# A change to a kernel

A Trainium2 kernel in raw Bass. Each change is traced through the code before it is run; then its result is given, and at the end why.

## The inputs

From the reference program:

~~~python
D_MODEL = 1024
BATCH = 1
SEQ = 512
DEPTH = 1
CHUNK = 64
POOL_WIDTH = D_MODEL // 2
POOL_GROUPS = 4
POOL_GROUP_DIM = POOL_WIDTH // POOL_GROUPS
POOL_WINDOWS = (2, 4, 8, 16)
CONV_WIDTH = D_MODEL // 2
CONV_K = 31
D_FF = 4 * D_MODEL
IN_COLS = POOL_WIDTH + 2 * CONV_WIDTH + 2 * D_MODEL
EPS = 1e-6
DEPTH_2 = 2
N_A_LAYERS = DEPTH_2 // 2
N_B_LAYERS = DEPTH_2 - N_A_LAYERS
A_HEADS = 8
A_DK = 128
A_DV = 128
A_CONV = 4
A_CHUNK = 64
A_QK = A_HEADS * A_DK
A_V = A_HEADS * A_DV
A_IN = 2 * A_QK + 2 * A_V + 2 * A_HEADS
B_HEADS = 16
B_KV_HEADS = 4
B_GROUP = B_HEADS // B_KV_HEADS
B_DH = 64
B_WINDOW = 128
B_BLOCK = 128
FFN_DIM = 2816
FFN_CONV = 3
_drawn_inputs = setup_inputs
def setup_inputs(seed=0):
    out = dict(first_inputs(seed))
    for name, value in second_inputs(seed + 1).items():
        if name != "x":
            out[name + "_2"] = value
    return out
def setup_inputs(seed=0):
    import zlib
    import numpy as np
    out = dict(_drawn_inputs(seed))
    spreads = {}
    factors = {'conv_ln_b': 5.376,
     'a_onorm_2': 3.128,
     'kv_norm_2': 4.917,
     'kv_b_2': 5.575,
     'b_norm_2': 8.0,
     'b_b_q_2': 8.0,
     'b_b_o_2': 14.699,
     'f_conv_b_2': 4.492,
     'b_sinks_2': 8.0}
    for name, (base, spread) in spreads.items():
        noise = np.random.default_rng([zlib.crc32(name.encode()), seed]).standard_normal(out[name].shape)
        drawn = base * np.exp(spread * noise) if base else spread * noise
        out[name] = __import__('jax').numpy.asarray(drawn.astype(out[name].dtype))
    for name, factor in factors.items():
        out[name] = (out[name] * factor).astype(out[name].dtype)
    return out
~~~

## The kernel

This version passes the check below. Parts that the changes do not touch are left out, as marked.

~~~python
from contextlib import ExitStack
import numpy as np
import concourse.bass as bass
from concourse import mybir
from concourse.alu_op_type import AluOpType as ALU
ACT = mybir.ActivationFunctionType
F32 = mybir.dt.float32
F32R = mybir.dt.float32r
P = 128
T = 512
NCH = T // P
HT = T // 2
D = 1024
KT = D // P
# ... lines 15 to 19 left out
SLOTS = 4
# ... lines 21 to 29 left out
U_MLP = U_WO + 8
U_DELTA = U_MLP + 64
U_AOUT = U_DELTA + 32
# ... lines 33 to 41 left out
for _name, _width in (
    ("mix_pre", KT), ("mix_post", KT), ("mlp_pre", KT), ("mlp_post", KT), ("a_norm", KT), ("kv_norm", KT),
# ... lines 44 to 61 left out
def build(nc, io):
    with ExitStack() as ctx:
# ... lines 64 to 67 left out
        POST = ("post0", "post1", "fin")
        so_far = {"one": 0, "sq": 0, "ss": 0, "hi": 0, "row": 0, "half": 0, "added": 0}
        for tag, squared, split in (("n0", 8, 8), ("ln", 4, 4), ("post0", 8, 0), ("n1", 8, 8), ("post1", 8, 0),
                                    ("na", 8, 8), ("nf0", 8, 8), ("kv", 8, 8), ("bn", 0, 8), ("n_f1", 8, 8),
# ... lines 72 to 81 left out
            so_far["R"] = NORMS[tag]["R"] + (tag in ("n0", "na", "nf0", "kv", "n_f1")) \
                + 2 * (tag in ("post0", "post1"))
        KINDS = {"hi": "hi", "lo": "hi", "sq": "sq", "ss": "ss", "sum": "one", "ms": "one", "rt": "one", "row": "row",
                 "R": "R", "half": "half", "added": "added"}
        FFN_STEPS = dict(half=2, pad=2, c0=44, tap=88, th=22, gate=22, prod=22, hi=22, lo=22)
# ... lines 87 to 93 left out
        def S(name):
            name = shared(name)[0]
            if name not in sems:
                sems[name] = ctx.enter_context(nc.semaphore(name))
            return sems[name]
        X = sb("X", KT * T)
        pairA = (sb("A_hi", KT * T, F32R), sb("A_lo", KT * T, F32R))
# ... lines 101 to 110 left out
        R = sb("R", T)
# ... lines 112 to 119 left out
        ps = [ctx.enter_context(nc.psum_tensor(f"ps{b}", [P, 512], F32)) for b in range(8)]
# ... lines 121 to 127 left out
        TW = (pw[0][:, 0:KT * 16], pw[1][:, 0:KT * 16])
# ... lines 129 to 158 left out
        def count(name, n):
            return n + CREDIT.get(name, 0) + shared(name)[1]
# ... lines 161 to 163 left out
        def rnd(base, i):
            assert base % SLOTS == 0
            return base // SLOTS + i
        def split_hi(act, r, s):
# ... lines 168 to 171 left out
        def split_lo(dve, r, s):
# ... lines 173 to 188 left out
        def ahead(eng, split, r, k):
            split(eng, r + (k + LEAD) // SLOTS, (k + LEAD) % SLOTS)
# ... lines 191 to 194 left out
        def blocks(pe, bank, s, pair, first, n, at=0, wait=None):
            for k in range(n):
# ... lines 197 to 199 left out
                hi, lo = tile(pair[0], first + k), tile(pair[1], first + k)
                pe.matmul(ps[bank][:], w_hi[:, c], hi, start=k == 0, stop=False)
                pe.matmul(ps[bank][:], w_hi[:, c], lo, start=False, stop=False)
                last = pe.matmul(ps[bank][:], w_lo[:, c], hi, start=False, stop=k == n - 1)
            return last
        def part_blocks(pe, bank, s, pair, first, end, total=KT, wait=None):
            for k in range(first, end):
# ... lines 207 to 209 left out
                hi, lo = tile(pair[0], k), tile(pair[1], k)
                pe.matmul(ps[bank][:], w_hi[:, c], hi, start=k == 0, stop=False)
                pe.matmul(ps[bank][:], w_hi[:, c], lo, start=False, stop=False)
                last = pe.matmul(ps[bank][:], w_lo[:, c], hi, start=False, stop=k == total - 1)
            return last
        def two_units(pe, r, pair, wait, late, n=KT):
# ... lines 216 to 222 left out
        def open_segment(pe, r, s, pair, first, end, wait, spare):
            if first == 0:
                pe.wait_ge(S(f"w_hi{s}"), count(f"w_hi{s}", r + 1))
                pe.wait_ge(S(f"w_lo{s}"), count(f"w_lo{s}", r + 1))
                if s < 2:
                    pe.wait_ge(S(f"evac{s + 2}"), count(f"evac{s + 2}", r))
            last = part_blocks(pe, open_bank(s, spare), s, pair, first, end, KT, wait)
            if end == KT:
                last.then_inc(S(f"unit_done{s}"), 1)
# ... lines 232 to 246 left out
        def open_row(pe, tag):
            pe.wait_ge(S(tag + "_rt"), count(tag + "_rt", 1))
            spread(pe, tok[:, NCH:2 * NCH], 3).then_inc(S(tag + "_row"), 1)
        def open_loaded(pe, r, pair, tag, spare):
            wait = pair_wait(tag)(pe)
            for q in range(4):
                for s in range(q):
# ... lines 254 to 256 left out
                    open_segment(pe, r, s, pair, 2 * q, 2 * q + 2, wait, spare)
# ... lines 258 to 261 left out
                elif q == 2:
                    open_segment(pe, r, q, pair, 0, 2 * q + 2, wait, spare)
            token_sums(pe, tag, KT, 2)
            open_segment(pe, r, 3, pair, 0, KT - 4, wait, spare)
            pe.wait_ge(S("cst_in"), count("cst_in", 16))
            open_row(pe, tag)
            open_segment(pe, r, 3, pair, KT - 4, KT, wait, spare)
        def open_by_tile(pe, r, pair, tag, spare):
# ... lines 270 to 277 left out
            token_sums(pe, tag, KT, 2)
            open_segment(pe, r, 3, pair, 0, KT, wait, spare)
        def open_late(pe, r, pair, tag, spare, late=2):
            wait = pair_wait(tag)(pe)
            for s in range(3):
                open_segment(pe, r, s, pair, 0, KT - late, wait, spare)
            token_sums(pe, tag, KT, 2)
            for s in range(3):
                open_segment(pe, r, s, pair, KT - late, KT, wait, spare)
            open_row(pe, tag)
            open_segment(pe, r, 3, pair, 0, KT, wait, spare)
# ... lines 289 to 293 left out
        def unit(pe, r, s, pair, n=KT, wait=None):
# ... lines 295 to 301 left out
        def first_norm_act(act):
# ... lines 303 to 305 left out
            for q in range(SLOTS):
# ... lines 307 to 315 left out
                else:
                    split_hi(act, 0, q)
# ... lines 318 to 320 left out
        def first_low_parts(dve):
            for q in range(SLOTS):
                for m in (2 * q, 2 * q + 1):
                    x_loaded(dve, m)
                    norm_lo(dve, "n0", "mix_pre", pairA, m)
                if q < 2:
                    for part, (ready, done) in enumerate((("early_hi", "early_lo"), (f"w_hi{q}", f"w_lo{q}"))):
                        dve.wait_ge(S(ready), count(ready, 1 if part else q + 1))
                        c = early_half(q, part)
                        nc.vector.tensor_tensor(w_lo[:, c], raw[:, c], w_hi[:, c].bitcast(F32), ALU.subtract)\
                            .then_inc(S(done), 1)
                else:
                    split_lo(dve, 0, q)
        def first_sum_squares(dve):
            for m in range(1, KT):
                dve.wait_ge(S("n0_sq"), count("n0_sq", m + 1))
                if m > 1:
# ... lines 338 to 344 stand in the diff
            for m in range(KT):
                if m == 0:
                    act.wait_ge(S(xtag), count(xtag, 1))
                    nc.scalar.activation(part_of(tile(pair[0], 0), 0), part_of(tile(X, 0), 0), ACT.Copy,
                                         scale=par_col(g, 0))
                    row_copy(0)
                    act.wait_ge(S(xtag), count(xtag, 3))
                    nc.scalar.activation(part_of(tile(pair[0], 0), 1), part_of(tile(X, 0), 1), ACT.Copy,
                                         scale=par_col(g, 0)).then_inc(S(tag + "_hi"), 1)
                    row_copy(1)
                else:
                    act.wait_ge(S(xtag), count(xtag, m + 3))
# ... lines 357 to 362 stand in the diff
            nc.scalar.activation(tile(SQ, m % 2), src, ACT.Square, scale=scale).then_inc(S(tag + "_sq"), 1)
        def part_of(ap, side):
            return ap[:, side * HT:(side + 1) * HT]
        def square_part(act, tag, side, src, scale=1.0):
            if side == 0:
                act.wait_ge(S(tag + "_ss"), count(tag + "_ss", KT - 3))
            nc.scalar.activation(part_of(tile(SQ, (KT - 1) % 2), side), src, ACT.Square, scale=scale)\
                .then_inc(S(tag + "_sq"), 1)
        def norm_lo(dve, tag, g, pair, m):
            dve.wait_ge(S(tag + "_hi"), count(tag + "_hi", m + 1))
            nc.vector.scalar_tensor_tensor(out=tile(pair[1], m), in0=tile(X, m), scalar=par_col(g, m),
                                           in1=tile(pair[0], m).bitcast(F32), op0=ALU.mult, op1=ALU.subtract)\
                .then_inc(S(tag + "_lo"), 1)
# ... lines 376 to 393 left out
        def token_sums(pe, tag, n, bank):
            pe.wait_ge(S(tag + "_ss"), count(tag + "_ss", n - 1))
            for c in range(NCH):
                last = pe.matmul(ps[bank][:, c:c + 1], SS[:, c * P:(c + 1) * P], ones[:, 0:1],
                                 start=c == 0, stop=c == NCH - 1)
            last.then_inc(S(tag + "_sum"), 1)
        def token_mean(dve, tag, bank, n):
            dve.wait_ge(S(tag + "_sum"), count(tag + "_sum", 1))
            nc.vector.tensor_scalar(tok[:, 0:NCH], ps[bank][:, 0:NCH], 1.0 / n, EPS, ALU.mult, ALU.add)\
                .then_inc(S(tag + "_ms"), 1)
        def token_mean_part(dve, tag, n, side):
            dve.wait_ge(S(tag + "_sum"), count(tag + "_sum", side + 1))
            c = slice(2 * side, 2 * side + 2)
            nc.vector.tensor_scalar(tok[:, c], ps[POST_BANKS[tag][1][side]][:, c], 1.0 / n, EPS, ALU.mult, ALU.add)\
                .then_inc(S(tag + "_ms"), 1)
        def token_rsqrt_parts(pool, tag):
            for side in range(2):
                pool.wait_ge(S(tag + "_ms"), count(tag + "_ms", side + 1))
                nc.gpsimd.tensor_tensor(tok[:, NCH + 2 * side:NCH + 2 * side + 2], tok[:, 2 * side:2 * side + 2],
                                        mhalf[:, 0:2], ALU.pow).then_inc(S(tag + "_rt"), 1)
        def token_rsqrt(pool, tag):
            pool.wait_ge(S(tag + "_ms"), count(tag + "_ms", 1))
            nc.gpsimd.tensor_tensor(tok[:, NCH:2 * NCH], tok[:, 0:NCH], mhalf[:, 0:NCH], ALU.pow)\
                .then_inc(S(tag + "_rt"), 1)
        def spread(pe, src, bank, chunks=range(NCH)):
# ... lines 419 to 421 left out
        def side_blocks(pe, bank, pair, side, first, end, n):
            s = SLOTS - 1
            for k in range(first, end):
                c = slice(s * 1024 + k * P, s * 1024 + (k + 1) * P)
                hi, lo = part_of(tile(pair[0], k), side), part_of(tile(pair[1], k), side)
                out = part_of(ps[bank[side]], side)
                pe.matmul(out, w_hi[:, c], hi, start=k == 0, stop=False)
                pe.matmul(out, w_hi[:, c], lo, start=False, stop=False)
                last = pe.matmul(out, w_lo[:, c], hi, start=False, stop=k == n - 1)
            return last
        POST_BANKS = {"post0": ((1, 6), (4, 2), (5, 7), 0), "post1": ((1, 6), (4, 2), (5, 7), 0),
                      "fin": ((5, 1), (2, 0), (3, 7), 6)}
        def last_unit(pe, pair, tag, n=KT):
# ... lines 435 to 442 left out
        def keep_warm(pe, n, bank=2):
            for _ in range(n):
                pe.matmul(ps[bank][:, 0:P], ones[:], ones[:], start=True, stop=True)
        def norm_pe(pe, tag):
# ... lines 447 to 449 left out
            keep_warm(pe, 2, idle)
            sums_last(pe, tag, sums[1], 1)
            keep_warm(pe, 4, idle)
            pe.wait_ge(S(tag + "_rt"), count(tag + "_rt", 2))
            spread(pe, tok[:, NCH:2 * NCH], rows[1], range(2, NCH)).then_inc(S(tag + "_row"), 1)
        def norm_row(act, tag, bank=2):
# ... lines 456 to 551 left out
        def delta_pe(pe, h, more):
            at = head_count(h)
            r = rnd(U_DELTA, h + 1)
# ... lines 555 to 704 left out
        def conv_c0(act, h, k):
            act.wait_ge(S(f"evac{k}"), count(f"evac{k}", rnd(U_DELTA, h) + 1))
            nc.scalar.activation(AC[k % 2], AU[k % 2][:, APAD:APAD + T], ACT.Copy,
                                 scale=half[:, bass.ds(8 + (k * 8 + h) * 4 + 3, 1)]).then_inc(S("d_c0"), 1)
        def conv_tanh(act, h, k):
# ... lines 710 to 712 left out
            else:
                act.wait_ge(S(f"evac{k}"), count(f"evac{k}", rnd(U_DELTA, h) + 1))
# ... lines 715 to 738 left out
        def delta_act(act, h, more):
            at = head_count(h)
            a = nc.scalar
            r = rnd(U_DELTA, h + 1)
# ... lines 743 to 753 left out
            ahead(act, split_hi, r, 0)
            ahead(act, split_hi, r, 1)
            for l in range(1, 6):
# ... lines 757 to 766 left out
                if more:
# ... lines 768 to 772 left out
                    elif l == 3:
                        ahead(act, split_hi, r, 2)
# ... lines 775 to 783 left out
            if more:
                ahead(act, split_hi, r, 3)
# ... lines 786 to 798 left out
        def conv_dve(dve, h, k, step, bank=None):
            at = head_count(h)
            v = nc.vector
            if step == 0:
                evacuate(dve, rnd(U_DELTA, h), k, AU[k % 2][:, APAD:APAD + T], 1.0, R[:], bank=bank)
# ... lines 804 to 832 left out
        def delta_dve(dve, h, more):
            at = head_count(h)
            v = nc.vector
            r = rnd(U_DELTA, h + 1)
# ... lines 837 to 972 left out
        def residual_act(act, base, tag, g, pair, end=False, opened=False, led=0):
            for i in range(2):
                for k in range(SLOTS):
                    m, r = 4 * i + k, rnd(base, i)
                    if opened and m < LEAD:
                        ahead(act, split_hi, r, k + LEAD)
                    elif led == 1:
                        if m < KT - 1 - LEAD * end:
                            ahead(act, split_hi, r, k + 1)
                    elif not (end and m >= KT - LEAD or opened and m < SLOTS or m < led):
                        ahead(act, split_hi, r, k)
# ... lines 984 to 994 left out
        def residual_dve(dve, base, tag, g, pair, bias=None, end=False, opened=False, led=0, banks=(0, 1, 0, 1)):
            for i in range(2):
                for k in range(SLOTS):
                    m, r = 4 * i + k, rnd(base, i)
                    if led != 1 and not (end and m >= KT - LEAD or opened and m < SLOTS or m < led):
                        ahead(dve, split_lo, r, k)
# ... lines 1001 to 1004 left out
                    if led == 1 and m < KT - 1 - LEAD * end:
                        ahead(dve, split_lo, r, k + 1)
                    if opened and m < LEAD:
                        ahead(dve, split_lo, r, k + LEAD)
# ... lines 1009 to 1029 left out
        def hidden_segment(pe, r, s, pair, first, end, n, wait=None, fresh=False):
# ... lines 1031 to 1068 left out
        def ffn_act(act, L, base, mid, ntag, next_tag, next_g, next_pair, end=False):
            t = f"f{L}"
            for up, down, first, n in ffn_bases(base):
                def one_round(i, begin):
                    for k in range(SLOTS):
                        r = rnd(up, i)
                        if begin and k == 0:
                            for ahead_k in range(SLOTS):
                                ahead(act, split_hi, r, ahead_k)
                            norm_row(act, ntag)
                            act.wait_ge(S(t + "_half"), count(t + "_half", 2))
                        if not begin and k % 2 == 0:
                            ahead(act, split_hi, r, k + 1)
# ... lines 1082 to 1091 left out
                        if side and (not begin or k == SLOTS - 1):
                            ahead(act, split_hi, r, k + 1)
# ... lines 1094 to 1101 left out
                if first + n < 22:
                    with act.Fori(0, 2) as i:
                        for k in range(SLOTS):
                            ahead(act, split_hi, rnd(down, i), k + 1)
                else:
                    residual_act(act, down, next_tag, next_g, next_pair, end, led=1)
        def ffn_dve(dve, L, base, mid, ntag, next_tag, next_g, next_pair, end=False):
# ... lines 1109 to 1116 left out
            for k in range(2):
                ahead(dve, split_lo, rnd(base, 0), k)
            token_mean(dve, ntag, 2, D)
            for k in range(2, SLOTS):
                ahead(dve, split_lo, rnd(base, 0), k)
            for up, down, first, n in ffn_bases(base):
                def one_round(i, begin):
                    for k in range(SLOTS):
# ... lines 1125 to 1131 left out
                        if not begin and side == 0:
                            ahead(dve, split_lo, r, k + 1)
# ... lines 1134 to 1146 left out
                        if side:
# ... lines 1148 to 1152 left out
                            if not begin or k == SLOTS - 1:
                                ahead(dve, split_lo, r, k + 1)
                hidden_rounds(dve, up, first, n, one_round)
                if first + n < 22:
                    with dve.Fori(0, 2) as i:
                        for k in range(SLOTS):
                            r = rnd(down, i)
                            ahead(dve, split_lo, r, k + 1)
# ... lines 1161 to 1193 left out
        def scores_pe(pe, t, n):
# ... lines 1195 to 1198 left out
            for b in (2 * n, 2 * n + 1):
                lo = max(b - 1, 0) * P
                size = P if b == 0 else 2 * P
                for e in range(2):
                    out = ps[SBANK[n][e]][:, (b % 2) * 256 + 256 - size:(b % 2) * 256 + 256]
                    last = pe.matmul(out, half_rows(QT[t % 2], e)[:, b * P:(b + 1) * P],
                                     half_rows(KA[t % 2], e)[:, lo:lo + size], start=True, stop=True)
# ... lines 1206 to 1295 left out
        def attention_act(act):
            a = nc.scalar
            for k in range(2):
                ahead(act, split_hi, rnd(U_KV, 0), k)
# ... lines 1300 to 1302 left out
            for k in range(2, SLOTS):
                ahead(act, split_hi, rnd(U_KV, 0), k)
# ... lines 1305 to 1318 left out
            def by_keys(t, e):
                if t > 1:
                    act.wait_ge(S("s_o"), count("s_o", t - 1))
                for n in range(2):
                    act.wait_ge(S("s_tr"), count("s_tr", 4 * t + 2 * e + n + 1))
                    lo = 0 if n else P
                    a.activation(PT[t % 2][e][:, n * T + lo:(n + 1) * T], ps[4 + n][:, lo:T], ACT.Copy)\
                        .then_inc(S("s_pt"), 1)
            for k in range(2):
                ahead(act, split_hi, rnd(U_Q, 0), k)
            for e in range(2):
                exps(0, e)
            for t in range(KT):
                ahead(act, split_hi, rnd(U_Q, (t + 2) // SLOTS), (t + 2) % SLOTS)
# ... lines 1333 to 1340 left out
        def attention_dve(dve):
            v = nc.vector
            for k in range(2):
                ahead(dve, split_lo, rnd(U_KV, 0), k)
            for m in range(4):
                norm_lo(dve, "bn", "b_norm", pairB, m)
            token_mean(dve, "kv", 2, D)
            for m in range(4, KT):
                norm_lo(dve, "bn", "b_norm", pairB, m)
            for k in range(2, SLOTS):
                ahead(dve, split_lo, rnd(U_KV, 0), k)
# ... lines 1352 to 1371 left out
            def scored(t, n):
# ... lines 1373 to 1375 left out
                lo = 0 if n else P
                for e in range(2):
                    v.scalar_tensor_tensor(out=SC[t % 2][e][:, n * T + lo:(n + 1) * T], in0=DD[:, lo:T],
                                           scalar=rowp[:, 32 + 2 * t + e:33 + 2 * t + e], in1=ps[SBANK[n][e]][:, lo:T],
# ... lines 1380 to 1422 left out
                if more:
                    scored(t + 1, 0)
                    scored(t + 1, 1)
                output_lo(t - 1)
                if more:
                    maxima(t + 1, 0)
                    maxima(t + 1, 1)
                    normalise(t + 1, 0)
                    if t + 2 < KT:
                        q_tile(t + 2)
                    normalise(t + 1, 1)
            output_lo(KT - 1)
            residual_dve(dve, U_BO, "n_f1", "f_norm1", pairB, bias="b_o", led=2, banks=(0, 1, 2, 3))
# ... lines 1436 to 1443 stand in the diff
                hi, lo = tile(pairA[0], k), tile(pairA[1], k)
                c = slice(k * 16, (k + 1) * 16)
# ... lines 1446 to 1465 stand in the diff
            for c in range(NCH):
                pe.matmul(chunk(ps[2], c), G[:, c:c + 1].broadcast_to([P, P]), tri, start=True, stop=True)
            pe.matmul(ps[7][0:HC, 0:P], G, tri, start=True, stop=True).then_inc(S("g_sum"), 1)
            pe.wait_ge(S("w_hi0"), count("w_hi0", rnd(U_DELTA, 1) + 1))
            pe.wait_ge(S("w_lo0"), count("w_lo0", rnd(U_DELTA, 1) + 1))
            pe.wait_ge(S("evac0"), count("evac0", rnd(U_DELTA, 1)))
            part_blocks(pe, 0, 0, pairA, 0, 4)
            for s in range(2, SLOTS):
                pe.wait_ge(S(f"evac{s}"), count(f"evac{s}", rnd(U_DELTA, 0) + 1))
            token_major_kq(pe, head_count(0))
            part_blocks(pe, 0, 0, pairA, 4, KT).then_inc(S("unit_done0"), 1)
            pe.wait_ge(S("g_done"), count("g_done", 4))
            pe.wait_ge(S("ekd_sub"), count("ekd_sub", 1))
            for h in range(HEADS - 1):
                delta_pe(pe, h, True)
            delta_pe(pe, HEADS - 1, False)
            for s in range(SLOTS):
                part_blocks(pe, open_bank(s, 4), s, pairB, KT - 1, KT, wait=o_wait(pe)).then_inc(S(f"unit_done{s}"), 1)
            for s in range(SLOTS):
                (unit_after_opening if s < 2 else unit)(pe, rnd(U_AOUT, 1), s, pairB)
            ffn_pe(pe, 0, U_FFN0, pairA, pairB, "nf0")
            attention_pe(pe)
            ffn_pe(pe, 1, U_FFN1, pairB, pairA, "n_f1", end=True)
            norm_pe(pe, "fin")
        def second_block_act(act):
# ... lines 1491 to 1509 stand in the diff
            a.activation(DT, ps[2][:], ACT.Copy).then_inc(S("d_gb"), 16)
            a.activation(EGC, ps[6][:, 64:64 + HC], ACT.Exp).then_inc(S("g_done"), 1)
            a.activation(EGL, ps[6][:, 128:128 + HC], ACT.Exp).then_inc(S("g_done"), 1)
            a.activation(NGC, ps[6][:, 64:64 + HC], ACT.Copy, scale=-1.0).then_inc(S("g_done"), 1)
            a.activation(GROW[0:HC, :], ps[7][0:HC, 0:P], ACT.Copy).then_inc(S("g_act"), 1)
            act.wait_ge(S("g_act"), count("g_act", 5))
            act.dma_start(gc_rows.rearrange("h (c t) -> (h c) t", c=NCH), GROW[0:HC, :]).then_inc(S("gc_out"), 16)
            act.wait_ge(S("ekd_sub"), count("ekd_sub", 1))
            a.activation(EKD, EKD, ACT.Exp).then_inc(S("g_done"), 1)
            conv_c0(act, 0, 2)
            decay_start(act, 0)
            kq_squares(act, head_count(0))
            conv_tanh(act, 0, 2)
# ... lines 1523 to 1525 left out
            with act.Fori(0, HEADS - 1) as h:
                delta_act(act, h, True)
            delta_act(act, HEADS - 1, False)
            residual_act(act, U_AOUT, "nf0", "f_norm0", pairA, opened=True)
            ffn_act(act, 0, U_FFN0, pairB, "nf0", "kv", "kv_norm", pairA)
            attention_act(act)
            ffn_act(act, 1, U_FFN1, pairA, "n_f1", "fin", None, None, end=True)
        def second_block_dve(dve):
            v = nc.vector
            for u in AU:
                v.memset(u[:, 0:APAD], 0.0).then_inc(S("zeros"), 1)
            v.memset(TTF, 0.0).then_inc(S("zeros"), 1)
            levels = cst[64:P, C_LVL:C_LVL + 6 * P].rearrange("p (l b t) -> p l b t", l=6, b=2)
            v.tensor_copy(levels[:, :, 0, :], levels[:, :, 1, :]).then_inc(S("zeros"), 1)
# ... lines 1540 to 1550 stand in the diff
            dve.wait_ge(S("tail_tok"), count("tail_tok", 1))
            for c in range(NCH):
                v.tensor_scalar(BA[:, c * 16:(c + 1) * 16], ps[6][:, c * 16:(c + 1) * 16],
                                tok[:, NCH + c:NCH + c + 1], None, ALU.mult).then_inc(S("g_v"), 1)
            dve.wait_ge(S("g_v"), count("g_v", 4))
            v.tensor_copy(hc(BETA), BAv[:, 0:8, :]).then_inc(S("g_v"), 1)
            v.tensor_tensor(hc(G), BAv[:, 8:16, :], rowp[:, 8:16].unsqueeze(2).broadcast_to([P, HEADS, NCH]),
                            ALU.add).then_inc(S("g_v"), 1)
            dve.wait_ge(S("g_v"), count("g_v", 6))
            v.scalar_tensor_tensor(out=Z1, in0=G, scalar=-1.0, in1=G, op0=ALU.mult, op1=ALU.max)\
                .then_inc(S("g_z"), 1)
            def conv0(k, *steps):
                for step in steps:
                    conv_dve(dve, 0, k, step, bank=open_bank(k, 4))
            dve.wait_ge(S("zeros"), count("zeros", ZEROS))
# ... lines 1566 to 1571 stand in the diff
            v.tensor_scalar(BETA, BETA, 0.5, 0.5, ALU.mult, ALU.add).then_inc(S("g_v"), 1)
            dve.wait_ge(S("g_v"), count("g_v", 8))
            v.tensor_tensor(hc(Z2), hc(Z1), NEA.unsqueeze(2).broadcast_to([P, HEADS, NCH]), ALU.mult)\
                .then_inc(S("g_v"), 1)
            dve.wait_ge(S("g_v"), count("g_v", 9))
# ... lines 1577 to 1582 stand in the diff
            dve.wait_ge(S("d_qkv"), count("d_qkv", 2))
            evacuate(dve, rnd(U_DELTA, 0), 3, AC[1], 0.5, R[:], bank=open_bank(3, 4))
            dve.wait_ge(S("g_sum"), count("g_sum", 2))
            dve.wait_ge(S("g_done"), count("g_done", 3))
            v.tensor_tensor(EKD, ps[6][:, 128:128 + HC], NGC, ALU.add).then_inc(S("ekd_sub"), 1)
            conv0(2, 1, 2, 3, 4)
            dve.wait_ge(S("g_done"), count("g_done", 4))
            decay_mask(dve, 0)
            kq_scales(dve, 0)
            with dve.Fori(0, HEADS - 1) as h:
                delta_dve(dve, h, True)
            delta_dve(dve, HEADS - 1, False)
            residual_dve(dve, U_AOUT, "nf0", "f_norm0", pairA, opened=True)
            ffn_dve(dve, 0, U_FFN0, pairB, "nf0", "kv", "kv_norm", pairA)
# ... lines 1597 to 1600 left out
            for side in range(2):
# ... lines 1602 to 1607 left out
                if side == 0:
                    token_mean_part(dve, "fin", D, 0)
            dve.wait_ge(S("fin_sq"), count("fin_sq", KT + 1))
            for side in range(2):
                dve.wait_ge(S("fin_row"), count("fin_row", side + 1))
                for m in range(KT):
                    if side == 0 and m == 2:
                        token_mean_part(dve, "fin", D, 1)
# ... lines 1616 to 1618 left out
        def second_block_pool(pool):
            sum_squares(pool, "na", KT)
            token_rsqrt(pool, "na")
# ... lines 1622 to 1639 left out
        def _(sp):
# ... lines 1641 to 1646 left out
            sp.dma_start(tailw, io["tail"]).then_inc(S("row_in"), 16)
# ... lines 1648 to 1662 left out
        def _(pe):
            credit(pe, *(f"unit_done{s}" for s in range(SLOTS)))
            pe.wait_ge(S("const"), count("const", 2))
            keep_warm(pe, 19)
# ... lines 1667 to 1679 left out
            def mix(g):
# ... lines 1681 to 1684 left out
                hi, lo = tile(pairB[0], g), tile(pairB[1], g)
                b = 2 + g % 2
                pe.matmul(ps[b][:], pw[0][:, c], hi, start=True, stop=False)
                pe.matmul(ps[b][:], pw[0][:, c], lo, start=False, stop=False)
# ... lines 1689 to 1706 left out
            for s in range(SLOTS):
                unit_wait(pe, rnd(U_BRANCH, 0), s)
                branch(s, 0, 4)
                if s == 0:
                    token_sums(pe, "ln", 4, 6)
                elif s == 1:
                    pe.wait_ge(S("ln_rt"), count("ln_rt", 1))
                    spread(pe, tok[:, NCH:2 * NCH], 7).then_inc(S("ln_row"), 1)
                branch(s, 1, 4).then_inc(S(f"unit_done{s}"), 1)
            for s in range(SLOTS):
                unit_wait(pe, rnd(U_BRANCH, 1), s)
                branch(s, 0, 0, pair_wait("ln")(pe))
                branch(s, 1, 0).then_inc(S(f"unit_done{s}"), 1)
            two_units(pe, rnd(U_WO, 0), pairA, pair_wait("br")(pe), 2)
            for i in range(2):
                for s in range(0 if i else 2, SLOTS - i):
                    unit(pe, rnd(U_WO, i), s, pairA)
            unit_wait(pe, rnd(U_WO, 1), SLOTS - 1)
            last_unit(pe, pairA, "post0")
            norm_pe(pe, "post0")
            keep_warm(pe, 8)
            def mlp_group(g, first, last=False):
                if first:
                    open_by_tile(pe, rnd(U_MLP, 0), pairA, "n1", 6)
                for i in range(1 if first else 0, 2):
                    for s in range(SLOTS):
                        (unit_after_opening if first and s < 2 else unit)(pe, rnd(U_MLP, g * 4 + i), s, pairA)
                def wait_mid(k):
                    pe.wait_ge(S("mlp_hi"), count("mlp_hi", g * 8 + k + 1))
                    pe.wait_ge(S("mlp_lo"), count("mlp_lo", g * 8 + k + 1))
                two_units(pe, rnd(U_MLP, g * 4 + 2), pairB, wait_mid, 2)
                for i in range(2):
                    for s in range(0 if i else 2, SLOTS - (last and i)):
                        unit(pe, rnd(U_MLP, g * 4 + 2 + i), s, pairB)
            mlp_group(0, True)
            with pe.Fori(1, 3) as g:
                mlp_group(g, False)
            mlp_group(3, False, True)
            unit_wait(pe, rnd(U_MLP, 15), SLOTS - 1)
            last_unit(pe, pairB, "post1")
            norm_pe(pe, "post1")
            keep_warm(pe, 8)
            second_block_pe(pe)
        @block.scalar
        def _(act):
            act.wait_ge(S("const"), count("const", 2))
            nc.scalar.activation(SS[:, 0:1], ones[:, 0:1], ACT.Copy)
            act.wait_ge(S("par_in"), count("par_in", 16))
            first_norm_act(act)
            def glu_round(i, first):
                if first:
                    for k in range(2, SLOTS):
                        ahead(act, split_hi, rnd(U_GLU, i), k)
                    norm_row(act, "n0")
                for k in range(SLOTS):
                    if not first:
                        ahead(act, split_hi, rnd(U_GLU, i), k)
                    if k % 2:
# ... lines 1765 to 1779 left out
            for k in range(SLOTS):
                ahead(act, split_hi, rnd(U_POOL, 0), k)
# ... lines 1782 to 1794 left out
            for i in range(4):
                for k in range(SLOTS):
                    ahead(act, split_hi, rnd(U_GATE, i), k)
# ... lines 1798 to 1809 left out
            for k in range(SLOTS):
                ahead(act, split_hi, rnd(U_BRANCH, 0), k)
# ... lines 1812 to 1826 left out
            for k in range(2):
                ahead(act, split_hi, rnd(U_BRANCH, 1), k)
            for k in range(SLOTS):
# ... lines 1830 to 1833 left out
                if k in (1, 2):
                    ahead(act, split_hi, rnd(U_BRANCH, 1), k + 1)
            act.dma_start(X[:], io["xT"]).then_inc(S("x_back"), 16)
            act.wait_ge(S("br_lo"), count("br_lo", 8))
            for i in range(2):
                for k in range(SLOTS):
                    m = 4 * i + k
                    if m < KT - 1:
                        ahead(act, split_hi, rnd(U_WO, i), k)
# ... lines 1843 to 1856 left out
                    if m == KT - 2:
                        ahead(act, split_hi, rnd(U_WO, i), SLOTS - 1)
                        ahead(act, split_hi, rnd(U_MLP, 0), 0)
            ahead(act, split_hi, rnd(U_MLP, 0), 1)
            norm_act(act, "n1", "mlp_pre", pairA, "post0", "x1")
            for k in range(2, SLOTS):
                ahead(act, split_hi, rnd(U_MLP, 0), k)
            def mlp_group(g, first, last):
                for i in range(2):
                    for k in range(SLOTS):
                        r = rnd(U_MLP, g * 4 + i)
                        opened = first and i == 0
                        if not opened:
                            ahead(act, split_hi, r, k)
                        n = g * 8 + 4 * i + k
                        evac_wait(act, r, k)
                        act.wait_ge(S("mlp_sq"), count("mlp_sq", n - 1))
                        bank = open_bank(k, 6) if opened else k % 2
                        nc.scalar.activation(TG[:, (k % 2) * T:(k % 2 + 1) * T], ps[bank][:], ACT.Relu)\
                            .then_inc(S(f"evac{k}"), 1)
                        act.wait_ge(S("mlp_sq"), count("mlp_sq", n + 1))
                        nc.scalar.activation(tile(pairB[0], 4 * i + k), MS[:, (k % 2) * T:(k % 2 + 1) * T], ACT.Copy)\
                            .then_inc(S("mlp_hi"), 1)
                for i in range(2):
# ... lines 1881 to 1886 stand in the diff
                            square_part(act, "post1", 1, part_of(tile(Y, KT - 1), 1))
                        elif last:
                            act.wait_ge(S(f"evac{k}"), count(f"evac{k}", rnd(U_MLP, g * 4 + 2 + i) + 1))
                            square(act, "post1", 4 * i + k, tile(Y, 4 * i + k))
            mlp_group(0, True, False)
            with act.Fori(1, 3) as g:
                mlp_group(g, False, False)
            mlp_group(3, False, True)
            second_block_act(act)
        @block.vector
        def _(dve):
            v = nc.vector
            credit(dve, *(f"evac{s}" for s in range(SLOTS)))
# ... lines 1900 to 1911 left out
            token_mean(dve, "n0", 2, D)
            for k in range(2, SLOTS):
                ahead(dve, split_lo, rnd(U_GLU, 0), k)
            def glu_round(i, first):
                for k in range(SLOTS):
                    r = rnd(U_GLU, i)
                    if not first:
                        ahead(dve, split_lo, r, k)
# ... lines 1920 to 1951 left out
            def split_ahead(u):
                if u + LEAD not in POOL_SPLIT_UNITS:
                    split_lo(dve, (u + LEAD) // SLOTS, (u + LEAD) % SLOTS)
# ... lines 1955 to 2001 left out
            token_mean(dve, "ln", 6, 4 * P)
            ahead(dve, split_lo, rnd(U_BRANCH, 0), 0)
# ... lines 2004 to 2008 left out
            ahead(dve, split_lo, rnd(U_BRANCH, 0), 1)
            gated_pool(1)
            ahead(dve, split_lo, rnd(U_BRANCH, 0), 2)
            ahead(dve, split_lo, rnd(U_BRANCH, 0), 3)
# ... lines 2013 to 2026 left out
            ahead(dve, split_lo, rnd(U_BRANCH, 1), 0)
            gated_pool(3)
            ahead(dve, split_lo, rnd(U_BRANCH, 1), 1)
            dve.wait_ge(S("br_part"), count("br_part", 4))
            for k in range(SLOTS):
# ... lines 2032 to 2036 left out
                                           op0=ALU.add, op1=ALU.mult).then_inc(S(name), 1)
                dve.wait_ge(S("br_part"), count("br_part", 4 + k + 1))
                dve.wait_ge(S(f"evac{k}"), count(f"evac{k}", r + 1))
                for half_ in range(2):
                    m = 2 * k + half_
                    if m > 1:
                        dve.wait_ge(S("br_lo"), count("br_lo", m - 1))
                    v.tensor_tensor(CTMP[:, half_ * T:(half_ + 1) * T], HS[m], [VA, TH][half_], ALU.add)\
                        .then_inc(S("br_sum"), 1)
                dve.wait_ge(S("br_sum"), count("br_sum", 2 * k + 2))
                if k in (1, 2):
                    ahead(dve, split_lo, r, k + 1)
            for i in range(2):
                for k in range(SLOTS):
# ... lines 2051 to 2057 stand in the diff
                def added(m, of, n, tmp):
                    dve.wait_ge(S(tag + "_t"), count(tag + "_t", n))
                    v.tensor_tensor(of(tile(X, m)), of(tile(X, m)), tmp, ALU.add).then_inc(S(xtag), 1)
                for side in range(2):
                    dve.wait_ge(S(tag + "_row"), count(tag + "_row", side + 1))
                    for m in range(2):
                        n = 2 * side + m + 1
                        tmp = scaled(m, lambda ap: part_of(ap, side), ps[POST_BANKS[tag][2][side]])
# ... lines 2066 to 2071 stand in the diff
                    dve.wait_ge(S(xtag), count(xtag, m + 1))
                    tmp = scaled(m, lambda ap: ap, R)
                    norm_lo(dve, next_tag, next_g, pairA, m - 1)
                    added(m, lambda ap: ap, m + 3, tmp)
                norm_lo(dve, next_tag, next_g, pairA, KT - 1)
            def post0_mean(side):
                token_mean_part(dve, "post0", D, side)
            ahead(dve, split_lo, rnd(U_MLP, 0), 0)
            post0_mean(0)
            dve.wait_ge(S("x_back"), count("x_back", 16))
            add_normed("post0", "x1", "mix_post", "n1", "mlp_pre", post0_mean)
            ahead(dve, split_lo, rnd(U_MLP, 0), 1)
            token_mean(dve, "n1", 2, D)
            for k in range(2, SLOTS):
                ahead(dve, split_lo, rnd(U_MLP, 0), k)
            def mlp_group(g, first, end=False):
                for i in range(2):
                    for k in range(SLOTS):
                        if not (first and i == 0):
                            ahead(dve, split_lo, rnd(U_MLP, g * 4 + i), k)
# ... lines 2092 to 2097 left out
                for i in range(2):
                    for k in range(SLOTS):
                        r = rnd(U_MLP, g * 4 + 2 + i)
                        m = 4 * i + k
                        ahead(dve, split_lo, r, k)
# ... lines 2103 to 2113 left out
            def last_part(side):
# ... lines 2115 to 2119 left out
                v.tensor_tensor(y, part_of(ps[POST_BANKS["post1"][0][side]], side), y, ALU.add)\
                    .then_inc(S(f"evac{SLOTS - 1}" if side else "post1_added"), 1)
            def post1_mean(side):
                dve.wait_ge(S("post1_sum"), count("post1_sum", side + 1))
                c = slice(2 * side, 2 * side + 2)
                v.scalar_tensor_tensor(out=tok[:, c], in0=ps[POST_BANKS["post1"][1][side]][:, c], scalar=1.0 / D,
                                       in1=tok[:, 8 + 2 * side:10 + 2 * side], op0=ALU.mult, op1=ALU.add)\
                    .then_inc(S("post1_ms"), 1)
                if side:
                    dve.wait_ge(S("pw_hi"), count("pw_hi", 2))
                    v.tensor_tensor(TW[1], tailw, TW[0].bitcast(F32), ALU.subtract).then_inc(S("pw_lo"), 1)
            last_part(0)
            v.scalar_tensor_tensor(out=tok[:, 8:12], in0=tok[:, 0:NCH], scalar=EPS, in1=tok[:, 0:NCH],
# ... lines 2133 to 2141 stand in the diff
            g_ = nc.gpsimd
            credit(pool, "o_lo")
            pool.sem_inc(S("gate_th"), CREDIT["gate_th"])
            pool.wait_ge(S("const"), count("const", 2))
            token_rsqrt(pool, "n0")
            pool.wait_ge(S("cst_in"), count("cst_in", 16))
            step = 0
            for g, window in enumerate(POOL_WINDOWS):
                u = UP[g]
                pool.wait_ge(S(f"evac{g}"), count(f"evac{g}", rnd(U_POOL, 0) + 1))
                pool.wait_ge(S("zeros"), count("zeros", 5))
                src, shift = u, 1
                while shift < window:
                    dst = PAB[step % 2]
                    lo = 2 * shift - 1
                    if step:
                        pool.wait_ge(S("pool_step"), count("pool_step", step))
                    g_.tensor_tensor(dst[:, lo:UPW], src[:, lo:UPW], src[:, lo - shift:UPW - shift], ALU.add)\
# ... lines 2160 to 2199 left out
            sum_squares(pool, "post1", KT)
            token_rsqrt_parts(pool, "post1")
# ... lines 2202 to 2205 left out
def _pack(inp):
# ... lines 2207 to 2265 left out
    for name, key in (("mix_pre", "norm_mix_pre"), ("mix_post", "norm_mix_post"), ("mlp_pre", "norm_mlp_pre"),
                      ("mlp_post", "norm_mlp_post"), ("a_norm", "a_norm_2"), ("kv_norm", "kv_norm_2"),
# ... lines 2268 to 2296 left out
    return {
# ... lines 2298 to 2300 left out
        "tail": a_in[:, 4 * D:].reshape(KT, P, 16).transpose(1, 0, 2).reshape(P, KT * 16),
        "row": row.reshape(1, 48),
    }
def kernel(**inputs):
# ... lines 2305 to 2313 left out
    return out.reshape(P, KT, T).transpose(2, 1, 0).reshape(1, T, D)
~~~

## The check

Each version is built for the chip and then run in the instruction-level simulator with its race detector on. The run must end, and the outputs must be finite and agree with the reference within bounds. A version can fail by a data race, a semaphore race, a deadlock, NaN or inf, wrong values, a read of memory that it has not written, or a refusal by the build. The simulator fills memory that was never written with NaN and refuses most reads of bytes that still belong to an earlier tile. The race detector takes semaphore waits and drains, with what follows from them, as order. Queue order serves between TensorE's matmuls and transposes, except in the row-tile case below; on another engine it does not order a compute instruction's write after an earlier compute instruction's read, whatever the distance. It also counts as data races, when nothing orders them, two engines on one PSUM bank and 32-partition quadrant, reads included; two matmuls from different row tiles of one tiling mode into one bank and quadrant; and two Pool instructions in which different Q7 cores both read or both write the same 16 partitions, the cores being counted from each operand's start partition. A wait on an engine's compute instruction covers its earlier compute instructions. Most reads of SBUF or PSUM bytes last written under another tensor's name are refused, padding included.

## Change 1, to the kernel above

~~~diff
--- before.py
+++ after.py
@@ -338,7 +338,7 @@
                     dve.wait_ge(S("n0_ss"), count("n0_ss", m - 1))
                 nc.vector.tensor_tensor(SS[:], FIRST_SQ[0] if m == 1 else SS[:], FIRST_SQ[m], ALU.add)\
                     .then_inc(S("n0_ss"), 1)
-        def norm_act(act, tag, g, pair, post, xtag):
+        def norm_act(act, tag, g, pair, post, xtag, behind={}):
             def row_copy(side):
                 act.wait_ge(S(xtag), count(xtag, 2 * side + 2))
                 nc.scalar.activation(part_of(R, side), part_of(ps[POST_BANKS[post][2][side]], side), ACT.Copy)                    .then_inc(S(post + "_R"), 1)
@@ -357,6 +357,8 @@
                     nc.scalar.activation(tile(pair[0], m), tile(X, m), ACT.Copy, scale=par_col(g, m))\
                         .then_inc(S(tag + "_hi"), 1)
                 square(act, tag, m, tile(X, m))
+                if m in behind:
+                    behind[m]()
         def square(act, tag, m, src, scale=1.0):
             if m > 1:
                 act.wait_ge(S(tag + "_ss"), count(tag + "_ss", max(1, m - 2)))
@@ -1436,8 +1438,10 @@
         def second_block_pe(pe):
             wait_na = pair_wait("na")(pe)
             for k in range(KT):
+                if k == KT - 1:
+                    token_sums(pe, "na", KT, 2)
                 pe.wait_ge(S("na_hi"), count("na_hi", k + 1))
-                for s in range(2):
+                for s in range(3):
                     open_hi(pe, rnd(U_DELTA, 0), s, pairA, k, 4)
                 if k == 0:
                     pe.wait_ge(S("pw_lo"), count("pw_lo", 2))
@@ -1446,20 +1450,18 @@
                 pe.matmul(ps[6][0:16, :], TW[0][:, c], hi, start=k == 0, stop=False)
                 pe.matmul(ps[6][0:16, :], TW[1][:, c], hi, start=False, stop=False)
                 pe.wait_ge(S("na_lo"), count("na_lo", k + 1))
-                for s in range(2):
+                last = pe.matmul(ps[6][0:16, :], TW[0][:, c], lo, start=False, stop=k == KT - 1)
+                if k == KT - 1:
+                    last.then_inc(S("tail"), 1)
+                for s in range(3):
                     open_lo(pe, s, pairA, k, 4)
-                last = pe.matmul(ps[6][0:16, :], TW[0][:, c], lo, start=False, stop=k == KT - 1)
-            last.then_inc(S("tail"), 1)
-            token_sums(pe, "na", KT, 2)
-            open_segment(pe, rnd(U_DELTA, 0), 2, pairA, 0, 3, wait_na, 4)
+            open_row(pe, "na")
+            open_segment(pe, rnd(U_DELTA, 0), 3, pairA, 0, 2, wait_na, 4)
             pe.wait_ge(S("tail_copy"), count("tail_copy", 1))
             for c in range(NCH):
                 last = pe.transpose(ps[6][:, c * 16:(c + 1) * 16], DT[0:16, c * P:(c + 1) * P], ident[0:16, 0:16])
             last.then_inc(S("tail_tok"), 1)
-            open_segment(pe, rnd(U_DELTA, 0), 2, pairA, 3, 6, wait_na, 4)
-            open_row(pe, "na")
-            open_segment(pe, rnd(U_DELTA, 0), 2, pairA, 6, KT, wait_na, 4)
-            open_segment(pe, rnd(U_DELTA, 0), 3, pairA, 0, KT, wait_na, 4)
+            open_segment(pe, rnd(U_DELTA, 0), 3, pairA, 2, KT, wait_na, 4)
             pe.wait_ge(S("g_tok"), count("g_tok", 1))
             pe.matmul(ps[6][:, 64:64 + HC], tri, G, start=True, stop=True)
             pe.matmul(ps[6][:, 128:128 + HC], ones[:], G, start=True, stop=True).then_inc(S("g_sum"), 1)
@@ -1491,19 +1493,18 @@
             a = nc.scalar
             act.wait_ge(S("row_in"), 32)
             a.activation(TW[0], tailw, ACT.Copy).then_inc(S("pw_hi"), 1)
-            for k in range(2):
-                ahead(act, split_hi, rnd(U_DELTA, 0), k)
-            norm_act(act, "na", "a_norm", pairA, "post1", "x2")
-            for k in range(2, SLOTS):
-                ahead(act, split_hi, rnd(U_DELTA, 0), k)
+            norm_act(act, "na", "a_norm", pairA, "post1", "x2",
+                     behind={3: lambda: ahead(act, split_hi, rnd(U_DELTA, 0), 1)})
             a.activation(NEA, rowp[:, 0:8], ACT.Exp).then_inc(S("g_act"), 1)
             norm_row(act, "na")
             act.wait_ge(S("g_z"), count("g_z", 1))
             a.activation(Z2, Z1, ACT.Exp, scale=-1.0).then_inc(S("g_act"), 1)
             a.activation(BETA, BETA, ACT.Tanh, scale=0.5).then_inc(S("g_act"), 1)
+            ahead(act, split_hi, rnd(U_DELTA, 0), 2)
             act.wait_ge(S("g_act"), count("g_act", 2))
             a.activation(Z2, Z2, ACT.Ln, bias=1.0).then_inc(S("g_act"), 1)
             conv_act(act, 0, 0)
+            ahead(act, split_hi, rnd(U_DELTA, 0), 3)
             conv_act(act, 0, 1)
             act.wait_ge(S("g_sum"), count("g_sum", 2))
             act.wait_ge(S("tail_tok"), count("tail_tok", 1))
@@ -1540,11 +1541,9 @@
             for b in range(2):
                 half_ = slice(64 * b, 64 * b + 64)
                 v.tensor_copy(ident64[half_], ident[half_, half_]).then_inc(S("zeros"), 1)
+            token_mean(dve, "na", 2, D)
             dve.wait_ge(S("tail"), count("tail", 1))
             v.tensor_copy(DT[0:16, :], ps[6][0:16, :]).then_inc(S("tail_copy"), 1)
-            token_mean(dve, "na", 2, D)
-            for k in range(1, SLOTS):
-                ahead(dve, split_lo, rnd(U_DELTA, 0), k)
             def hc(ap):
                 return ap.rearrange("p (h c) -> p h c", c=NCH)
             dve.wait_ge(S("na_rt"), count("na_rt", 1))
@@ -1566,6 +1565,7 @@
             dve.wait_ge(S("na_R"), count("na_R", 1))
             conv0(0, 0)
             conv0(1, 0)
+            ahead(dve, split_lo, rnd(U_DELTA, 0), 2)
             dve.wait_ge(S("g_act"), count("g_act", 4))
             v.scalar_tensor_tensor(out=Z1, in0=G, scalar=0.0, in1=Z2, op0=ALU.max, op1=ALU.add)\
                 .then_inc(S("g_v"), 1)
@@ -1577,6 +1577,7 @@
             v.tensor_scalar(G, Z2, -1.0, None, ALU.mult).then_inc(S("g_tok"), 1)
             conv0(0, 1, 2, 3)
             conv0(0, 4)
+            ahead(dve, split_lo, rnd(U_DELTA, 0), 3)
             conv0(1, 1, 2, 3)
             conv0(1, 4)
             conv0(2, 0)
@@ -1881,6 +1882,7 @@
                     for k in range(SLOTS):
                         ahead(act, split_hi, rnd(U_MLP, g * 4 + 2 + i), k)
                         if last and 4 * i + k == KT - 1:
+                            ahead(act, split_hi, rnd(U_DELTA, 0), 0)
                             act.wait_ge(S("post1_added"), count("post1_added", 1))
                             square_part(act, "post1", 0, part_of(tile(Y, KT - 1), 0))
                             act.wait_ge(S(f"evac{k}"), count(f"evac{k}", rnd(U_MLP, g * 4 + 2 + i) + 1))
@@ -2051,7 +2053,7 @@
                     ahead(dve, split_lo, rnd(U_WO, i), k)
             def add_normed(tag, xtag, g, next_tag, next_g, mean):
                 def scaled(m, of, row):
-                    tmp = of(ps[3 + m % 2][:])
+                    tmp = of(ps[3 - m if m < 2 else 5 + 2 * (m % 2)][:])
                     v.scalar_tensor_tensor(out=tmp, in0=of(tile(Y, m)), scalar=par_col(g, m), in1=of(row[:]),
                                            op0=ALU.mult, op1=ALU.mult).then_inc(S(tag + "_t"), 1)
                     return tmp
@@ -2066,6 +2068,7 @@
                         added(m, lambda ap: part_of(ap, side), n, tmp)
                         if n == 1:
                             mean(1)
+                            dve.wait_ge(S(tag + "_ms"), count(tag + "_ms", 2))
                 norm_lo(dve, next_tag, next_g, pairA, 0)
                 dve.wait_ge(S(tag + "_R"), count(tag + "_R", 2))
                 for m in range(2, KT):
@@ -2133,9 +2136,10 @@
                                    op0=ALU.mult, op1=ALU.mult).then_inc(S("r_power"), 1)
             dve.wait_ge(S("r_power"), count("r_power", 1))
             post1_mean(0)
+            ahead(dve, split_lo, rnd(U_DELTA, 0), 0)
             last_part(1)
             add_normed("post1", "x2", "mlp_post", "na", "a_norm", post1_mean)
-            ahead(dve, split_lo, rnd(U_DELTA, 0), 0)
+            ahead(dve, split_lo, rnd(U_DELTA, 0), 1)
             second_block_dve(dve)
         @block.gpsimd
         def _(pool):
~~~

### Trace

1. The hunks in order.
- `norm_act` gains `behind`, callbacks run after the square of tile m.
- `second_block_pe`: `token_sums(pe, "na", KT, 2)` moves to the start of k = 7. The unit opened per tile grows from s = 0, 1 to s = 0, 1, 2. The tail matmul into `ps[6]` moves ahead of `open_lo`. `open_row` moves earlier, and unit 3 is split 0..2 and 2..8 around the transposes.
- `second_block_act`: the four `ahead(act, split_hi, rnd(U_DELTA, 0), k)` calls are redistributed: 1 behind tile 3, 2 after the BETA tanh, 3 between the two `conv_act` calls.
- `second_block_dve`: `token_mean` moves before the `tail` wait, the splits 1..3 leave, and 2 and 3 return later.
- MLP scalar part: `ahead(..., 0)` is added at the last m = 7.
- `add_normed`: the scratch banks change from `3 + m % 2` to 3, 2, then 5 or 7. A wait on `tag + "_ms"` is added after `mean(1)`.
- Vector main: split 0 goes before `last_part(1)`, split 1 after `add_normed`.

2. Order of the splits. ACT now issues 0 (end of MLP), 1 (behind m = 3), 2, 3. DVE issues 0, 1, 2, 3. Both run in unit order with none lost or doubled: four before, four after on each engine. The bodies of `split_hi` and `split_lo` are left out, so their inner waits are unseen.

3. Could ACT's new split 0 stall the square that `last_unit` needs? It stands before `square_part(act, "post1", 0, ...)`. The body of `last_unit` is left out. In the post0 phase ACT issues `ahead(act, split_hi, rnd(U_MLP, 0), 0)` at `m == KT - 2`, before the tile-7 squares, with the same `last_unit` routine. The placement relative to the final unit is therefore matched there, and no cycle shows in the printed lines.

4. `token_sums` at k = 7. It waits for `na_ss` = 7. That needs the squares of tiles 0..7, which need ACT's `na_hi` and X tiles and the Pool's sums. DVE produces X 7 through `added(7)`, which waits on `na_t` style counts of its own. None of these waits on PE's k = 7 matmuls. The split behind m = 3 may wait on a weight slot, but the MLP units that free slots precede this block on PE. Closed on the printed dependencies.

5. `token_mean(dve, "na", 2, D)` before the `tail` wait. PE issues the sums before the final tail matmul, so `na_sum` arrives without `tail`. The DT copy follows and PE waits for `tail_copy` only after `open_row`, which needs `na_rt`, which needs `na_ms`. DVE has issued that first. No cycle.

6. `add_normed` with the new banks, tag post0. `POST_BANKS["post0"]` is `((1, 6), (4, 2), (5, 7), 0)`: products in 1 and 6, sums in 4 and 2, rows in 5 and 7, idle 0. The scratch expression gives m = 0 → 3, m = 1 → 3 - 1 = 2, m = 2 → 5, m = 3 → 7, m = 4 → 5, m = 7 → 7.

7. Banks 5 and 7 for m ≥ 2: are the rows still being read? ACT reads them in `row_copy`, each followed by an increment of `post + "_R"`. DVE runs `dve.wait_ge(S(tag + "_R"), count(tag + "_R", 2))` before the m = 2 loop, and from there the row operand is `R`. DVE's own earlier reads of rows 5 and 7 lie in instructions whose `_t` it has waited on in `added`. PE's spread finished before `_row` 2. These banks are clean.

8. Reuse of bank 5: m = 4 writes what `added(2)` read. At m = 4 the loop first waits `xtag` for m + 1 = 5, which counts four half-tile additions plus the one of m = 2. That covers the read.

9. Bank 2 for m = 1: it also holds the side-1 token sums, columns 2:4. Does the scratch for side 0, columns 0:256, overwrite them before they are read? `mean(1)` reads them after n = 1, and the added `dve.wait_ge(S(tag + "_ms"), count(tag + "_ms", 2))` orders that read before the m = 1 write. The overlap with the sums is closed, and so is PE's write of them, through `_sum` 2.

10. Who else touches bank 2 in that interval? `def keep_warm(pe, n, bank=2)` writes `ps[bank][:, 0:P]`. Inside `norm_pe` the printed calls pass `idle`, which is 0 here. After it the PE block has `norm_pe(pe, "post0")` and then `keep_warm(pe, 8)`, with no bank, hence bank 2, columns 0:128, all 128 partitions. After post1 the same pair of lines stands. Neither is in the diff.

11. What orders those eight matmuls against DVE? PE's last wait before them is `pe.wait_ge(S(tag + "_rt"), count(tag + "_rt", 2))`. The Pool raises `_rt` 2 after `_ms` 2, so PE is ordered after `mean(1)` only. DVE goes on after the same `_ms` 2 to `scaled(1)` side 0, writing `ps[2][:, 0:256]`, and `added` then reads it. No wait by PE names `post0_t` or `x1` before the warm-up matmuls. In the other direction, DVE's side 0 has waited for `_row` 1, `_sum` 2 and `_ms` 2, none of which covers PE's later writes.

12. Side 1, m = 1: DVE waits `_row` 2, raised by the second spread. The warm-up matmuls are issued after that spread, so the wait does not cover them. DVE writes `ps[2][:, 256:512]`, other columns but the same bank and the same quadrants, and then reads it. The Trainium skill's PSUM page states that TensorE writing and VectorE accessing one bank and quadrant together is a collision even at disjoint columns. The side-0 case overlaps on actual bytes, columns 0:128, as well.

13. Was this safe before? The old scratch was banks 3 and 4, so after `mean(1)` DVE left bank 2 alone until the next norm's sums. The warm-up matmuls had only the `mean(1)` read to respect, and `_rt` 2 gave that. The change introduces the conflict.

14. Remaining places. Bank 4 leaves the scratch set, which suits unit 2 opening per tile if `open_bank(2, 4)` is 4 (its body is left out). Unit 3 would open after all `na_hi`, whose X 6 addition has read bank 5. Row "na" goes to bank 3, whose last scratch use was m = 0, side 1. The tail in `ps[6]` follows as before, and `tail_tok` still follows `tail_copy`. Nothing further turns up.

15. Weighing. The splits and moved waits form no visible cycle. The bank 2 conflict lies in the post0 phase, early in the program, and no printed wait orders it on any schedule. Overwritten scratch could also give wrong X values, but the missing order is what the detector should meet first. The forecast is a data race on `ps[2]` between `keep_warm(pe, 8)` and `scaled(1)` / `added(1)`.

Verdict before the run: it fails with a data race (chance of passing: 6 in 100).

### Result

The version failed with a data race.

~~~text
PsumBankConflict: PSUM bank conflict (core 0): PE WRITE(ps2) and the earlier DVE READ(ps2) both use PSUM bank 2, partitions 0-31, and nothing orders them: the earlier instruction is DVE instruction #274 and engine PE is only synchronized with DVE instructions through #272.
Prior Instruction I-13074 : DVE TensorTensor wait:S[post0_t]>=2 out=[dt.float32@X_set+512:[[4096, 128], [1, 256]]] in=[dt.float32@X_set+512:[[4096, 128], [1, 256]], dt.float32@ps2_set:[[512, 128], [1, 256]]] op=AluOpType.add  update:S[x1]++1
Current Instruction I-1555 :  PE Matmult out=[dt.float32@ps2_set:[[512, 128], [1, 128]]] in=[dt.float32@ones_set:[[128, 128], [1, 128]], dt.float32@ones_set:[[128, 128], [1, 128]]] start_tensor_calc=True stop_tensor_calc=True tile_size=(128, 128) tile_position=(0, 0) 
  Fil
~~~

## Trying a fix

Steps 10 to 12 found this fault. DVE instruction #274 is the `x1` addition after `post0_t` 2, reading `ps2`; PE, synchronized only through #272, writes columns 0:128 from `keep_warm(pe, 8)`. Both warm-ups need the idle bank 0; post1 has the same slip.

~~~diff
--- before.py
+++ after.py
@@ -1726,5 +1726,5 @@
             last_unit(pe, pairA, "post0")
             norm_pe(pe, "post0")
-            keep_warm(pe, 8)
+            keep_warm(pe, 8, POST_BANKS["post0"][3])
             def mlp_group(g, first, last=False):
                 if first:
@@ -1747,5 +1747,5 @@
             last_unit(pe, pairB, "post1")
             norm_pe(pe, "post1")
-            keep_warm(pe, 8)
+            keep_warm(pe, 8, POST_BANKS["post1"][3])
             second_block_pe(pe)
         @block.scalar
~~~

Bank 0 is the idle bank that `norm_pe` already warms, so its earlier readers should be ordered, and the scratch of `add_normed` uses only banks 3, 2, 5 and 7. The next unit there starts with `start=k == 0`, behind the warm-ups in PE order. No semaphore count changes. The remaining risk is a hidden second fault in the moved splits or the third unit opened per tile, whose helpers are left out; it weighs less than the cure. Chance of passing: 80 in 100.

The patched version passed the check.

The pass confirms that bank 0 clears the conflict for the check; no chip ran it. The patch cures the fault, adds no wait and gives up nothing printed. "Both warm-ups need the idle bank 0" is too strong: a wait could also order them. That `norm_pe` warms bank 0, and that the next unit there begins with `start=k == 0`, rest on left-out lines. The post1 hunk was not tested alone. No other place to mend shows.

## Why change 1 failed

The deciding rule is the check's, and the Trainium skill's PSUM page has it too: TensorE writing a bank and quadrant while VectorE accesses it collides, even at disjoint columns. In the passing kernel `3 + m % 2` kept scratch in banks 3 and 4, so `_rt` 2 was order enough. A chip would be harmed when the two overlap; on side 0 a matmul landing between `scaled(1)` and `added(1)` would also overwrite scratch in columns 0:128.

The trace in hindsight. The forecast was right. Steps 10 and 11 decided it, and step 12's same-bank rule matches the message.

Step 4 is false in its words "waits on `na_t` style counts of its own". `added` waits on `tag + "_t"`, and the call passes `"post1"`, so the semaphore is `post1_t`, with count m + 3 = 10 for m = 7. Its conclusion stands.

Steps 2, 3 and 14 rested on left-out bodies: the splits, `last_unit` and `open_bank`. Step 10 took `idle` as 0 from `POST_BANKS`, its assignment being left out. The patched version passed with the rest of change 1 in place, so for the check none of these places holds a second fault.

To carry over. When scratch moves to another PSUM bank, list every access by another engine to that bank and its quadrants in the interval, dummy matmuls with a default bank argument included, and check that a semaphore wait or a drain, with what follows from it, orders each against the new reads and writes.
